# A change to a kernel

A Trainium2 kernel in Tile. Each change is traced through the code before it is run; then its result is given, and at the end why.

## The inputs

From the reference program:

~~~python
D_MODEL = 2048
BATCH = 1
SEQ = 1024
DEPTH = 1
DEC_BATCH = 8
DEC_SEQ = 8
PAST_LEN = 4096
PAGE_SIZE = 128
D_MIX = D_MODEL
HEAD_DIM_A = 64
D_A = (3 * D_MIX) // 8
H_A = D_A // HEAD_DIM_A
D_B = D_MIX // 4
G_B = 4
C_B = D_B // G_B
CHUNK_B = 128
D_C = D_MIX - D_A - D_B
DH_C = 128
H_C = D_C // DH_C
CHUNK_C = 128
CONV_W = 4
PATTERNS = ((128, 1), (512, 4), (2048, 16))
WIN_MAX = 2048
BLK_A = 128
N_BUCKETS = 32
MAX_DIST = 2048
EPS = 1e-6
_SIZES = (D_A, D_A, D_A, D_A, D_B, D_B, D_B, 2 * D_C, D_C, D_C, D_C, H_C, H_C)
D_IN = sum(_SIZES)
SPLIT_IDX = tuple(int(s) for s in np.cumsum(_SIZES)[:-1])
kernel_name = 'hybrid_dilated_gmlp_mlstm_decoder_step'
_first_inputs = setup_inputs
_narrow_inputs = setup_inputs
~~~

The reference program's inputs, by name, type and shape:

~~~text
x_prompt: float32 [1, 1024, 2048]
x_sample: float32 [8, 8, 2048]
c_prompt: float32 [1, 2048]
c_sample: float32 [8, 2048]
cache_k_win: float32 [1, 8, 2048, 12, 64]
cache_v_win: float32 [1, 8, 2048, 12, 64]
state_conv: float32 [1, 8, 3, 1536]
state_C: float32 [1, 8, 6, 128, 128]
state_n: float32 [1, 8, 6, 128]
state_m: float32 [1, 8, 6]
rel_bias: float32 [32, 12]
norm_g: float32 [1, 2048]
ada_w: float32 [1, 2048, 6144]
ada_b: float32 [1, 6144]
w_in: float32 [1, 2048, 8460]
qn_g: float32 [1, 64]
kn_g: float32 [1, 64]
sgu_g: float32 [1, 512]
sgu_w: float32 [1, 4, 128, 128]
sgu_b: float32 [1, 4, 128]
conv_w: float32 [1, 4, 1536]
conv_b: float32 [1, 1536]
f_bias: float32 [1, 6]
i_bias: float32 [1, 6]
hn_g: float32 [1, 768]
w_out: float32 [1, 2048, 2048]
~~~

## The kernel

This version passes the check below. Parts that the changes do not touch are left out, as marked.

~~~python
import math
from collections import deque
from contextlib import ExitStack
import numpy as np
import concourse.bass as bass
import concourse.tile as tile
from concourse import mybir
FT = mybir.dt.float32
FR = mybir.dt.float32r
I32 = mybir.dt.int32
AF = mybir.ActivationFunctionType
OP = mybir.AluOpType
AX = mybir.AxisListType
D = 2048
NPR = 1024
NB = 8
NT = 8
NSM = NB * NT
TOK = NPR + NSM
CH = ((0, 384), (384, 384), (768, 320))
BLK = ((0, 128, 256), (0, 128, 256), (0, 128, 192))
KT = 16
HA, HC, GB = 12, 6, 4
# ... lines 24 to 46 left out
_FIELDS = (
    ("ident", 128), ("cmask", 128), ("bcmask", 64), ("bc01", 64), ("bm01", 8), ("half", 32), ("low", 1), ("ones", 1),
# ... lines 49 to 57 left out
class Weights:
# ... lines 59 to 62 left out
    def dma_to(self, j):
        while self.nd <= min(j, len(self.jobs) - 1):
            src, nk = self.jobs[self.nd]
            t = self.pool.tile([128, 512], FT, tag="wraw", name="wraw", bufs=4)
            d = t[:, :nk * 128]
            self.nc.sync.dma_start(d.rearrange("p (j c) -> p j c", j=2) if len(src.shape) == 3 else d, src)
            self.raw[self.nd] = t
            self.nd += 1
    def split_to(self, j):
        while self.ns <= min(j, len(self.jobs) - 1):
            self.low(self.high(), self.nc.gpsimd)
    def high(self):
        self.dma_to(self.ns)
        n = self.jobs[self.ns][1] * 128
        raw = self.raw.pop(self.ns)
        wh = self.pool.tile([128, 512], FR, tag="wh", name="wh", bufs=4)
        wl = self.pool.tile([128, 512], FR, tag="wl", name="wl", bufs=4)
        self.nc.scalar.copy(wh[:, :n], raw[:, :n])
        self.parts[self.ns] = (wh, wl)
        self.ns += 1
        return raw, wh, wl, n
    def low(self, x, eng):
        raw, wh, wl, n = x
        eng.tensor_tensor(wl[:, :n], raw[:, :n], wh[:, :n].bitcast(FT), op=OP.subtract)
    def get(self, ahead=True):
        j = self.n
        self.n += 1
        if ahead:
            self.split_to(j + 2)
            self.dma_to(j + 5)
        return self.parts.pop(j)
def body(tc, I, O):
    nc = tc.nc
    V, S, T, G, SP = nc.vector, nc.scalar, nc.tensor, nc.gpsimd, nc.sync
    stack = ExitStack()
    PS = bass.MemoryType.PSUM
    def pool(name, st=None, **kw):
        return (st or stack).enter_context(tc.tile_pool(name=name, **kw))
# ... lines 101 to 105 left out
    ev = pool("ev", ph1, bufs=1)
    bgs = ExitStack()
    bgp = pool("bgp", bgs, bufs=1, space=PS)
    def slot(name, dt=FT):
        return up.tile([128, TOK], dt, tag="s", name=name)
    def et(name="e"):
        return ev.tile([128, 388], FT, tag="e", name=name, bufs=7)
    def bank(name="bg"):
        return bgp.tile([128, 512], FT, tag="bg", name=name, bufs=4)
    skew = tc.dram_tile([HA, 128, LB], FT, name="skew")
    bvec = tc.dram_tile([HA, LB], FT, name="bvec")
    vbD = tc.dram_tile([GB, 128, TOK], FT, name="vbD")
    qD = tc.dram_tile([6, 128, NPR], FT, name="qD")
    zD = tc.dram_tile([6, 128, TOK], FT, name="zD")
    yD = tc.dram_tile([KT, 128, TOK], FT, name="yD")
    ngD = tc.dram_tile([HC, TOK], FT, name="ngD")
    wcD = tc.dram_tile([HC, 16], FT, name="wcD")
    oD = tc.dram_tile([KT, 128, TOK], FT, name="oD")
# ... lines 124 to 126 left out
    state = {"acc": 0.0, "rate": 1.0}
    def later(f, n=3):
        stores.append([n, f])
    def step(q):
        while q:
            try:
                next(q[0])
# ... lines 134 to 145 left out
    def tick():
        age()
        step(hp)
        state["acc"] += state["rate"]
        while state["acc"] >= 1.0:
            state["acc"] -= 1.0
            step(lp)
    def weave(*gens):
        gens = deque(gens)
        while gens:
            g = gens.popleft()
            try:
                next(g)
                gens.append(g)
# ... lines 160 to 166 left out
    SP.dma_start(cst, I["cst"])
# ... lines 168 to 173 left out
    def rsqrt(out, a, p, shape, tag):
        t = ev.tile([128, 32], FT, tag="rs", name="rs", bufs=2)
# ... lines 176 to 179 left out
        V.tensor_scalar(out.bitcast(I32), a.bitcast(I32), -0.5, 1597463007.0, op0=OP.mult, op1=OP.add)
        for _ in range(3):
            V.tensor_tensor(t, out, out, op=OP.mult)
            V.scalar_tensor_tensor(t, t, -0.5, a, op0=OP.mult, op1=OP.mult)
            V.scalar_tensor_tensor(out, t, 1.5, out, op0=OP.add, op1=OP.mult)
    NST = 4
    win, wout = I["win"], I["wout"]
    def wsrc(t, i, k0, nk):
        return t[i, :, k0 * 128:(k0 + nk) * 128]
    jobs = []
    for g in range(8):
        for j in range(0, NST, 2):
            jobs.append((win[j:j + 2, :, 256 * g:256 * g + 256].rearrange("j p c -> p j c"), 4))
    for j in range(NST, len(TILES)):
        for q in range(4):
            jobs.append((wsrc(win, j, 4 * q, 4), 4))
    KA = list(range(10, 16)) + list(range(6, 10))
    KB = list(range(6))
    for dm in range(KT):
        jobs += [(wsrc(wout, dm, k0, nk), nk) for k0, nk in ((10, 4), (14, 2), (6, 4))]
    for dm in range(KT):
        jobs += [(wsrc(wout, dm, k0, nk), nk) for k0, nk in ((0, 4), (4, 2))]
    W = Weights(nc, wp, jobs)
    def products(ps, n, wh, wl, rows, t0, first, last):
        for i, (rh, rl) in enumerate(rows):
            a = slice(i * 128, (i + 1) * 128)
            T.matmul(ps[:, :n], wh[:, a], rh[:, t0:t0 + n], start=first and i == 0, stop=False)
            T.matmul(ps[:, :n], wh[:, a], rl[:, t0:t0 + n], start=False, stop=False)
            T.matmul(ps[:, :n], wl[:, a], rh[:, t0:t0 + n], start=False, stop=last and i == len(rows) - 1)
    ND9 = 9
    gate = cp.tile([128, KT, ND9], FT, name="gate")
    knew = cp.tile([128, 2, 2, NSM], FT, name="knew")
    qg8 = cp.tile([128, 1], FT, name="qg8")
    V.tensor_scalar(qg8, C("qg"), 0.125, None, op0=OP.mult)
    st0 = ExitStack()
    s0 = pool("start", st0, bufs=1)
    def big(name, p=128):
        return s0.tile([p, TOK], FT, tag="big", name=name, bufs=5)
    def token_sums(ps, sq, first, last):
        for c, (t0, n) in enumerate(CH):
            T.matmul(ps[32 * c:32 * c + 32, :n], C("ones").to_broadcast([128, 32]), sq[:, t0:t0 + n], start=first,
                     stop=last, skip_group_check=True)
# ... lines 222 to 228 stand in the diff
            T.transpose(ps[:, 96 * j:96 * j + 96], t[:96, 128 * j:128 * j + 128], ident[:96, :96])
        T.transpose(ps[:, 192:256], t[:64, 256:384], ident[:64, :64])
        T.transpose(ps[:, 256:288], t[64:96, 192:320], ident[64:96, 64:96])
        ss, rs = et("ss")[:, 0:9], et("rs9")[:, 0:9]
        V.tensor_scalar(ss.rearrange("p (c j) -> p j c", c=3), ps[:, :288].rearrange("p (j c x) -> p j c x", j=3, c=3)[:, :, :, 0],
                        1.0 / n, EPS, op0=OP.mult, op1=OP.add)
        rsqrt(rs, ss, 128, (128, 9), "r")
        for _ in range(wait):
            yield
        for c, (t0, n) in enumerate(CH):
            ps = bank("rb")
            for j, o in enumerate(BLK[c]):
                T.transpose(ps[:, o:o + 128], rs[:, 3 * c + j:3 * c + j + 1].to_broadcast([128, 128]), ident)
            S.copy(out[:, t0:t0 + n], ps[:, :n])
            yield
    csp = s0.tile([128, KT, 32], FT, name="csp")
    G.memset(csp, 0.0)
    c9 = csp[:, :, 0:ND9]
    craw, ctt = (et(x)[:, :KT * ND9].rearrange("p (k r) -> p k r", k=KT) for x in ("craw", "ctt"))
    SP.dma_start(craw, I["cT"])
# ... lines 249 to 278 stand in the diff
                j = 2 * i + r
                T.matmul(ps[32 * j:32 * j + 32, :], csp[:, 4 * s_ + j, :], t[:, r, :], start=(s_ == 0), stop=(s_ == 3),
                         skip_group_check=True)
        used[0] += 2
    def ada_half(k):
        ps = bank("ad")
        for s_ in range(4):
            t = adr.popleft()
            for r in range(4):
                T.matmul(ps[32 * r:32 * r + 32, 0:256], csp[:, 4 * s_ + r, :], t[:, r, :], start=(s_ == 0), stop=(s_ == 3),
                         skip_group_check=True)
            used[0] += 1
            if s_ < 3:
# ... lines 292 to 298 stand in the diff
        for i in range(n):
            S.copy(t[i], ps[:, 256 * i:256 * i + 256])
        return t
    def ada_turn(t):
        ps = bank("at")
        n = 2 * len(t)
        for r in range(n):
            T.transpose(ps[:, 128 * r:128 * r + 128], t[r // 2][:, 128 * (r % 2):128 * (r % 2) + 128], ident)
        s = ev.tile([128, 4, ND9], FT, tag="ads", name="ads", bufs=2)
# ... lines 308 to 333 stand in the diff
        m = md[:, :nk]
        V.tensor_tensor(m[:, :, 0, :], a4[:, :, 0, :], row("adab", k), op=OP.add)
# ... lines 336 to 398 stand in the diff
            for r in range(4):
                V.tensor_scalar(gate[:, k + r, :], ads[:, r, :],
                                C("adab", 2 * KT + k + r, 2 * KT + k + r + 1), None, op0=OP.add)
        yield
    def bias_vectors():
        parts = ((gt("oc"), 0, TOK), (gp.tile([128, LB - TOK], FT, name="oc2"), TOK, LB))
        for t, a, b in parts:
            SP.dma_start(t[0:32, :b - a], I["onehot"][:, a:b])
            SP.dma_start(t[64:64 + HA, :b - a], I["cadd"][:, a:b])
        for _ in range(12):
            yield
        while hp:
            yield
        for t, a, b in parts:
            for o in range(0, b - a, 512):
                n = min(512, b - a - o)
                ps = bank("bv")
                T.matmul(ps[:HA, :n], C("rel", rows=32), t[0:32, o:o + n], start=True, stop=True)
                v = t[64:64 + HA, o:o + n]
                V.tensor_tensor(v, ps[:HA, :n], v, op=OP.add)
                yield
            later(lambda t=t, a=a, b=b: SP.dma_start(bvec[:, a:b], t[64:64 + HA, :b - a]))
        for _ in range(6):
            yield
        SP.dma_start(skew[:, 0:8], bvec[:, None, :].to_broadcast([HA, 8, LB]))
        for h in range(HA):
            for _ in range(4):
                yield
            SP.dma_start(skew[h, 8:128], bvec[h:h + 1].to_broadcast([120, LB]))
        yield
    def big(name, p=128):
        return s0.tile([p, TOK], FT, tag="big", name=name, bufs=5)
    ifw = []
    def gate_weights():
        raw = s0.tile([128, 1024], FT, tag="ad", name="ifr", bufs=4)
        SP.dma_start(raw[:, :512], I["wif"])
        w = s0.tile([128, KT, 2, 32], FR, tag="ad", name="ifw", bufs=4)
        r3 = raw[:, :512].rearrange("p (k c) -> p k c", k=KT)
        S.copy(w[:, :, 0, :], r3)
        V.tensor_tensor(w[:, :, 1, :], r3, w[:, :, 0, :].bitcast(FT), op=OP.subtract)
        ifw.append(w)
# ... lines 440 to 470 stand in the diff
            for j in range(NST):
# ... lines 472 to 525 stand in the diff
    def column(j, handler, during=None):
        ps = [None] * 3
        for q in range(4):
            wh, wl = W.get()
            for c, (t0, n) in enumerate(CH):
                if q == 0:
                    ps[c] = mm.tile([128, 512], FT, tag="mm", name="mm")
                products(ps[c], n, wh, wl, [(hH[k], hL[k]) for k in range(4 * q, 4 * q + 4)], t0, q == 0, q == 3)
                if q == 3:
                    handler(c, ps[c], t0, n)
                tick()
            if during is not None:
                during(q)
    col = {x: i for i, x in enumerate(TILES)}
    nat = cp.tile([128, 9, 4, HC], FT, name="nat")
    wcb = cp.tile([128, HC, 16], FT, name="wcb")
    s_m = cp.tile([HC, NB], FT, name="smt")
    p_m = cp.tile([HC, 1], FT, name="pmt")
    ift = []
    def gate_column():
        ift.append(big("ift"))
        R, w = ift[0], ifw[0]
        for c, (t0, n) in enumerate(CH):
            ps = mm.tile([128, 512], FT, tag="mm", name="mm")
            for k in range(KT):
                T.matmul(ps[0:64, :n], w[:, k].rearrange("p s c -> p (s c)"), hH[k][:, t0:t0 + n], start=(k == 0),
                         stop=False, skip_group_check=True)
                T.matmul(ps[0:32, :n], w[:, k, 0, :], hL[k][:, t0:t0 + n], start=False, stop=(k == KT - 1),
                         skip_group_check=True)
            S.copy(R[0:64, t0:t0 + n], ps[0:64, :n])
    def gates_prep():
        R = ift[0]
        for c, (t0, n) in enumerate(CH):
            ps = bank("if")
            T.matmul(ps[:38, :n], C("gif", rows=64), R[0:64, t0:t0 + n], start=True, stop=True)
            S.copy(R[:38, t0:t0 + n], ps[:38, :n])
            yield
        ig, lf, t2, bh = (big(x, HC) for x in ("ig", "lf", "t2", "bh"))
        mt = slot("mt")[:HC]
        m9 = s0.tile([HC, 3, NB, 9], FT, name="m9")
        mp = s0.tile([HC, 3, 16], FT, name="mp")
        S.activation(ig, R[0:HC, :], AF.Identity, bias=C("ifb", rows=HC))
        S.activation(lf, R[32:32 + HC, :], AF.Identity, bias=C("ifb", rows=HC, r0=32))
        S.activation(t2, lf, AF.Abs)
        S.activation(t2, t2, AF.Exp, scale=-1.0)
        V.tensor_scalar(t2, t2, 1.0, None, op0=OP.add)
        S.activation(t2, t2, AF.Ln)
        yield
        V.scalar_tensor_tensor(lf, lf, 0.0, t2, op0=OP.min, op1=OP.subtract)
        G.memset(t2, 1.0)
        G.memset(t2[:, :NPR].rearrange("p (c t) -> p c t", t=128)[:, :, 0:1], 0.0)
        G.memset(t2[:, NPR:].rearrange("p (c t) -> p c t", t=NT)[:, :, 0:1], 0.0)
        V.tensor_tensor_scan(bh, t2, lf, 0.0, op0=OP.mult, op1=OP.add)
# ... lines 579 to 581 left out
        V.tensor_copy(m9[:, 0, :, 1:], lf[:, NPR:].rearrange("p (b t) -> p b t", b=NB))
        V.tensor_copy(m9[:, 1, :, 0:1], C("m0", rows=HC)[:, :, None])
        V.tensor_copy(m9[:, 1, :, 1:], ig[:, NPR:].rearrange("p (b t) -> p b t", b=NB))
        V.tensor_tensor_scan(m9[:, 2].rearrange("p b t -> p (b t)"), m9[:, 0].rearrange("p b t -> p (b t)"),
                             m9[:, 1].rearrange("p b t -> p (b t)"), 0.0, op0=OP.add, op1=OP.max)
        V.tensor_copy(mt[:, NPR:].rearrange("p (b t) -> p b t", b=NB), m9[:, 2, :, 1:])
# ... lines 588 to 594 left out
        V.tensor_tensor(ng, bh, mt, op=OP.subtract)
        V.tensor_copy(mp[:, 1, 0:8], ng[:, :NPR].rearrange("p (c t) -> p c t", t=128)[:, :, 127])
        V.tensor_copy(mp[:, 1, 8:], ng[:, NPR:].rearrange("p (c t) -> p c t", t=NT)[:, :, 7])
# ... lines 598 to 604 left out
        V.tensor_tensor(R[0:HC], ig, bh, op=OP.subtract)
        for view, k, sl in ((slice(0, NPR), 128, slice(0, 8)), (slice(NPR, TOK), NT, slice(8, 16))):
            def v3(x):
                return x[:, view].rearrange("p (c t) -> p c t", t=k)
            sh = [HC, 8, k]
            V.tensor_tensor(v3(t2), v3(R[0:HC]), mp[:, 1, sl][:, :, None].to_broadcast(sh), op=OP.add)
            V.tensor_tensor(v3(bh), v3(ng), mp[:, 0, sl][:, :, None].to_broadcast(sh), op=OP.add)
# ... lines 612 to 617 left out
        for b0, nb in ((0, 4), (4, 4)):
            ps = bank("nt")
# ... lines 620 to 624 left out
        ps = bank("nt")
# ... lines 626 to 630 left out
    def h_va(p):
        def nat_v(c, t, n):
            yield
            ps = bank("vn")
# ... lines 635 to 640 left out
            S.copy(o[:, :128 * full], ps[:, :128 * full])
            r0 = CH[c][0]
# ... lines 643 to 645 left out
            if n % 128:
                S.copy(o[:NSM, 128 * full:128 * full + 128], ps[:NSM, 128 * full:128 * full + 128])
                later(lambda: SP.dma_start(O["s_v"][:, 128 * p:128 * p + 128], o[:NSM, 128 * full:128 * full + 128]))
            yield
        def f(c, ps, t0, n):
# ... lines 651 to 653 left out
            S.copy(t[:, :n], ps[:, :n])
            hp.append(nat_v(c, t, n))
        return f
    gate_column()
    lp.append(weave(gates_prep(), ada_gates()))
# ... lines 659 to 664 left out
    sel = pool("qk", bgs, bufs=1).tile([96, 3, 128], FR, name="sel")
    t = et("sel")
    SP.dma_start(t[:96, :128], I["sel"][:96])
    V.memset(sel.bitcast(FT), 0.0)
    for c in range(3):
        r = slice(32 * c, 32 * c + 32)
        V.tensor_copy(sel[r, c, :], t[r, :128])
    def rms(cc, g, emit):
        yield
        ps = bank("rq")
        for c, (t0, n) in enumerate(CH):
            T.matmul(ps[32 * c:32 * c + 32, :n], C("half"), cc[c][1][:, :n], start=True, stop=True, skip_group_check=True)
# ... lines 677 to 689 left out
        yh, yc = (ev.tile([128, 388], FR, tag="e", name=x, bufs=7)[:96, :384] for x in ("yh", "yc"))
        yield
        S.copy(yh, y)
        yield
        V.scalar_tensor_tensor(yc, y, C("low", rows=96), yh.bitcast(FT), op0=OP.mult, op1=OP.subtract)
        yield
        for c, (t0, n) in enumerate(CH):
            raw = cc[c][0]
            ps = bank("rb")
# ... lines 699 to 703 left out
    def h_qka(p, isk):
        qd, i = divmod(p, 2)
        def emit(c, t, t0, n):
# ... lines 707 to 715 left out
            for h in range(2):
                a = slice(64 * h, 64 * h + 64)
                o = 16 * i + 8 * h
                V.tensor_copy(qst_[0][a, qd % 2, i, :, o:o + 8], t[a, npr:n].rearrange("p (b t) -> p b t", b=NB))
        cc = []
        def f(c, ps, t0, n):
            if c == 0:
                drain(hp)
            raw, sq = et("raw"), et("sq")
            S.copy(raw[:, :n], ps[:, :n])
            S.activation(sq[:, :n], ps[:, :n], AF.Square)
            cc.append((raw, sq))
            if c == 2:
                hp.append(rms(cc, C("kg") if isk else qg8, emit))
# ... lines 730 to 738 left out
    sconv = mp_.tile([128, 12, NB, 3], FT, name="sconv")
    SP.dma_start(sconv, I["sconv"])
    pcv = mp_.tile([128, 12, 3], FT, name="pcv")
    pnt = mp_.tile([128, HC], FT, name="pnt")
    snt = mp_.tile([128, HC, NB], FT, name="snt")
    mt_ = {}
    def mtile(name, bufs):
        return mp_.tile([128, TOK], FT, tag=name, name=name, bufs=bufs)
    def h_v(h):
        def f(c, ps, t0, n):
            if c == 0:
                mt_["v", h] = mtile("vT", 2)
            S.copy(mt_["v", h][:, t0:t0 + n], ps[:, :n])
# ... lines 752 to 768 left out
    def h_qk(h, isk):
        m = h + HC * isk
        keep = {}
        def f(c, ps, t0, n):
# ... lines 773 to 781 left out
            S.copy(R[:, 3:3 + npr], ps[:, :npr])
            keep["R"] = R
            if c == 2:
                Rs = ev.tile([128, NB, 11], FT, tag="Rs", name="Rs", bufs=1)
                S.copy(Rs[:, :, 3:], ps[:, npr:n].rearrange("p (b t) -> p b t", b=NB))
            u, t = et("u"), et("t")
            S.activation(u[:, :npr], R[:, 0:npr], AF.Identity, scale=cw[:, m, 0:1], bias=cb[:, m:m + 1])
# ... lines 789 to 791 left out
            if c == 2:
                V.tensor_copy(pcv[:, m, :], R[:, npr:npr + 3])
                V.tensor_copy(Rs[:, :, 0:3], sconv[:, m])
                us = u[:, npr:n].rearrange("p (b t) -> p b t", b=NB)
                V.tensor_scalar(us, Rs[:, :, 0:NT], cw[:, m, 0:1], cb[:, m:m + 1], op0=OP.mult, op1=OP.add)
                for j in range(1, 4):
                    V.scalar_tensor_tensor(us, Rs[:, :, j:j + NT], cw[:, m, j:j + 1], us, op0=OP.mult, op1=OP.add)
# ... lines 799 to 802 left out
    def small(name, shape, bufs=2):
        return mp_.tile(shape, FT, tag=name, name=name, bufs=bufs)
    def mlstm(h):
        vT, gT, qT, kT = (mt_.pop((x, h)) for x in "vgqk")
        for _ in range(3):
            yield
        ngm = slot("ngm")
        SP.dma_start(ngm, dap(ngD, h * TOK, [[0, 128], [1, TOK]]))
        c0 = []
        for i in range(2):
            c0.append(mp_.tile([128, 4, 129], FT, tag="c0", name="c0", bufs=2))
            SP.dma_start(c0[i][:, :, 0:128], I["C0"][h, :, 4 * i * 128:(4 * i + 4) * 128].rearrange("k (b v) -> k b v", b=4))
        yield
        V.tensor_tensor(ngm[:, :NPR].rearrange("p (c t) -> p c t", t=128),
                        ngm[:, :NPR].rearrange("p (c t) -> p c t", t=128),
                        C("cmask")[:, None, :].to_broadcast([128, 8, 128]), op=OP.add)
# ... lines 819 to 826 left out
        def first(c, p):
            a = slice(128 * c, 128 * c + p)
            b1 = bank("b1")
# ... lines 830 to 833 left out
        def second(c, p, b1):
# ... lines 835 to 837 left out
            a = slice(128 * c, 128 * c + p)
            S.activation(E[:p, :p], ngm[:p, a], AF.Exp, bias=nat[:p, c, 0, h:h + 1])
# ... lines 840 to 854 left out
        for c in range(8):
            tmp = None
            if c:
                b2 = bank("b2")
# ... lines 859 to 864 left out
            b3 = bank("b3")
# ... lines 866 to 875 left out
            if c == 6:
                qm = et("qm")
                G.memset(qm[:, :320], 0.0)
                G.tensor_copy(qm[:, :320].rearrange("p (i j x) -> p i j x", i=2, j=4)[:, :, :, 0:NT],
# ... lines 880 to 886 left out
        b2 = bank("b2")
        for j in range(4):
            for i in range(2):
                T.matmul(b2[32 * i:32 * i + 32, 0:129], qm[:, 160 * i + 32 * j:160 * i + 32 * j + 32], c0[i][:, j, :],
                         start=(j == 0), stop=(j == 3), skip_group_check=True)
# ... lines 892 to 894 left out
        kv = ev.tile([128, 388], FR, tag="e", name="kvp", bufs=7)
        kwh, vns, kwl = kv[:, 0:128], kv[:, 128:256], kv[:, 256:384]
        S.copy(kwh[:p], kw[:p])
        S.copy(kwh[p:], kw[:p])
        S.copy(vns[:p], vn[:p, :128])
        yield
        b3 = bank("b3")
        T.matmul(b3[:p, 0:129], A[:p, :p], vn[:p], start=True, stop=True)
        T.matmul(b3[:, 256:264], kw[:p], C("bm01", rows=p), start=True, stop=True)
        for r in (slice(0, p), slice(p, 128)):
            V.tensor_tensor(kwl[r], kw[:p], kwh[:p].bitcast(FT), op=OP.subtract)
        V.tensor_tensor(vns[p:], vn[:p, :128], vns[:p].bitcast(FT), op=OP.subtract)
# ... lines 907 to 910 left out
        for i in range(2):
            c = c0[i][:, :, 0:128]
            G.tensor_tensor(c, c, wcs[:, 4 * i:4 * i + 4][:, :, None].to_broadcast([128, 4, 128]), op=OP.mult)
            vm = mp_.tile([128, 4, 128], FR, tag="vm", name="vm", bufs=1)
            V.tensor_tensor(vm, vns.bitcast(FT)[:, None, :].to_broadcast([128, 4, 128]),
                            C("bm01", 4 * i, 4 * i + 4)[:, :, None].to_broadcast([128, 4, 128]), op=OP.mult)
            yield
            yield
            b3 = bank("b3")
# ... lines 920 to 930 left out
        V.tensor_tensor(sc, sc, em, op=OP.max)
        V.reciprocal(sc, sc)
        V.tensor_tensor(r2, sc, sc, op=OP.mult)
        V.tensor_tensor(r2, r2, ssq, op=OP.mult)
        V.tensor_scalar(r2, r2, 1.0 / 128, EPS, op0=OP.mult, op1=OP.add)
        rsqrt(den, r2, 128, (128, 9), "m")
        V.tensor_tensor(sc, sc, den, op=OP.mult)
        yield
        yield
        for g in range(2):
            for c in range(4 * g, 4 * g + 4):
                a = slice(128 * c, 128 * c + 128)
                S.activation(kT[:, a], kT[:, a], AF.Copy, scale=sc[:, c:c + 1])
            yield
        S.activation(nds, nds, AF.Copy, scale=sc[:NSM, 8:9])
        for g in range(2):
            b1 = bank("b1")
# ... lines 948 to 952 left out
        b1 = bank("b1")
# ... lines 954 to 958 left out
    for h in range(HC):
# ... lines 960 to 965 left out
        lp.append(mlstm(h))
# ... lines 967 to 979 left out
    SP.dma_start(wT, I["sguw"])
    SP.dma_start(wTs, I["sguws"])
    SP.dma_start(bbc, dap(I["sgub"], 0, [[0, 128], [128, GB], [1, 128]]))
    ms = {}
    def gt(name):
        return gp.tile([128, TOK], FT, tag="g", name=name, bufs=7)
    def sgu():
        G.affine_select(wT, wT, pattern=[[0, GB], [1, 128]], compare_op=OP.is_ge, fill=0.0, base=0,
                        channel_multiplier=-1)
        V.tensor_tensor(wTs, wTs, C("bc01", rows=NSM)[:, None, :].to_broadcast([NSM, GB, NSM]), op=OP.mult)
        vr = []
        for g in range(GB):
            vr.append(gt("vr"))
            SP.dma_start(vr[g], vbD[g])
        for _ in range(6):
            yield
        ps = bank("st")
        for g in range(GB):
            sq = gt("sqt")
            S.activation(sq, vr[g], AF.Square)
            yield
            token_sums(ps, sq, g == 0, g == GB - 1)
        rb = gt("rb")
        yield from token_rsqrt(ps, 512, rb, 3)
# ... lines 1004 to 1007 left out
        for g in range(GB):
            vn = gt("vnat")
            vs = gp.tile([NSM, 128], FT, tag="vs", name="vs", bufs=2)
            for i in range(2):
                ps = bank("vt")
                for j in range(4):
                    T.transpose(ps[:, 128 * j:128 * j + 128], vr[g][:, 512 * i + 128 * j:512 * i + 128 * j + 128], ident)
                S.copy(vn[:, 512 * i:512 * i + 512], ps)
                yield
            ps = bank("vt")
            T.transpose(ps[:NSM, 0:128], vr[g][:, NPR:], ident)
            S.copy(vs, ps[:NSM, 0:128])
            yield
            m = gt("m")
            for i in range(2):
                ps = bank("mx")
# ... lines 1024 to 1026 left out
                V.tensor_tensor(m[:, 512 * i:512 * i + 512].rearrange("p (j t) -> p j t", j=4),
                                ps.rearrange("p (j t) -> p j t", j=4),
                                bbc[:, g, None, :].to_broadcast([128, 4, 128]), op=OP.add)
                yield
            ps = bank("mx")
            T.matmul(ps[:, 0:NSM], vs, wTs[:, g, :], start=True, stop=True)
            V.tensor_tensor(m[:, NPR:].rearrange("p (b t) -> p b t", b=NB),
                            ps[:, 0:NSM].rearrange("p (b t) -> p b t", b=NB),
                            bbc[:, g, None, 0:NT].to_broadcast([128, NB, NT]), op=OP.add)
# ... lines 1036 to 1054 left out
    qst = slot("qst")[:, :1024].rearrange("p (q i b x) -> p q i b x", q=2, i=2, b=NB)
    G.memset(qst, 0.0)
    qst_.append(qst)
    lp.append(sgu())
    lp.append(bias_vectors())
# ... lines 1060 to 1072 left out
    def kv_dma(n):
        while kvn[0] < min(n, len(kv)):
            x, qd, hf, i = kv[kvn[0]]
            t = ap_.tile([128, 4, 512], FT, tag="k", name="kv", bufs=3)
            SP.dma_start(t, I[x][qd, hf, i].rearrange("p (b c) -> p b c", b=4))
            kvq.append(t)
# ... lines 1079 to 1083 left out
    def sample(qd):
# ... lines 1085 to 1090 left out
        for b in range(4):
            a = slice(32 * b, 32 * b + 32)
# ... lines 1093 to 1097 left out
        for _ in range(4 if qd else 8):
            yield
        V.tensor_tensor(bt[:, 0:768].rearrange("p (a c) -> p a c", c=8), bA[:, :, None].to_broadcast([128, 96, 8]),
                        C("mA")[:, None, :].to_broadcast([128, 96, 8]), op=OP.add)
        for hf in range(2):
# ... lines 1103 to 1105 left out
            for i in range(5):
                k = kv_get()
                if i % 2 == 0:
                    ps = bank("sq")
                o = 256 * (i % 2)
                for x in range(2):
                    for b in range(4):
                        T.matmul(ps[32 * b:32 * b + 32, o:o + 256], qst[:, qd % 2, x, 4 * hf + b, :],
                                 k[:, b, 256 * x:256 * x + 256], start=(x == 0), stop=(x == 1), skip_group_check=True)
                w = 512
                if i == 4:
                    w = 264
                    for x in range(2):
                        for b in range(4):
                            t = NT * (4 * hf + b)
                            T.matmul(ps[32 * b:32 * b + 32, 256:264], qst[:, qd % 2, x, 4 * hf + b, :],
                                     knew[:, qd % 2, x, t:t + NT], start=(x == 0), stop=(x == 1), skip_group_check=True)
# ... lines 1123 to 1130 left out
            S.activation(sm, sm, AF.Exp, bias=mx[:, 3:4], accum_out=mx[:, 4:5])
# ... lines 1132 to 1134 left out
            V.tensor_tensor(s64.rearrange("p (b t) -> p b t", b=NB), sm[:, None, 1280:].to_broadcast([128, NB, NT]),
                            C("mN", 8 * hf, 8 * hf + 8)[:, :, None].to_broadcast([128, NB, NT]), op=OP.mult)
            yield
            yield
            def turn(j):
                ps = bank("sT")
                pt = ap_.tile([128, 256], FT, tag="pt", name="pt", bufs=3)
                if j == 5:
                    T.transpose(ps[:NSM, 0:128], s64, ident)
                    S.copy(pt[:NSM, :128], ps[:NSM, :128])
                else:
# ... lines 1146 to 1148 left out
                    S.copy(pt, ps[:, :256])
                return pt
            os_ = bank("os")
# ... lines 1152 to 1154 left out
            for i in range(5):
                v = kv_get()
                for x in range(2):
                    for b in range(4):
                        T.matmul(os_[32 * b:32 * b + 32, :256], pts[i][:, 128 * x + 32 * b:128 * x + 32 * b + 32],
                                 v[:, b, 256 * x:256 * x + 256], start=(i == 0 and x == 0), stop=False,
                                 skip_group_check=True)
# ... lines 1162 to 1165 left out
            for b in range(4):
                T.matmul(os_[32 * b:32 * b + 32, :256], pts[5][:NSM, 32 * b:32 * b + 32], vn, start=False, stop=True,
                         skip_group_check=True)
            ost = ap_.tile([128, 256], FT, tag="pt", name="ost", bufs=3)
            S.copy(ost, os_[:, :256])
            yield
            ps = bank("ot")
            for i in range(2):
                T.transpose(ps[:, 128 * i:128 * i + 128], ost[:, 128 * i:128 * i + 128], ident)
            ob = ap_.tile([128, 2, 4, NT], FT, tag="ob", name="ob", bufs=1)
            for i in range(2):
                o4 = ps[:, 128 * i:128 * i + 128].rearrange("p (b h t) -> p b h t", b=4, h=4)
                for h in range(2):
                    a = slice(64 * h, 64 * h + 64)
# ... lines 1180 to 1192 left out
    for qd in range(2):
        lp.append(sample(qd))
# ... lines 1195 to 1197 left out
    lp.append(sample(2))
    yH, yL = {}, {}
    raws, zs = {}, {}
    def fetch_y(k):
        raws[k] = slot("yraw")
# ... lines 1203 to 1206 left out
    def load_y(k, eng=V):
# ... lines 1208 to 1210 left out
        yH[k], yL[k] = slot("yH", FR), slot("yL", FR)
        S.copy(yH[k], raw)
        eng.tensor_tensor(yL[k], raw, yH[k].bitcast(FT), op=OP.subtract)
# ... lines 1214 to 1237 left out
    def prep(hd):
# ... lines 1239 to 1241 left out
        kr = slot("kr")
        for s_ in range(2):
            SP.dma_start(kr[64 * s_:64 * s_ + 64, :NPR], O["p_k"][64 * hd:64 * hd + 64, :])
        qr = slot("qr")
        for s_ in range(2):
            SP.dma_start(qr[64 * s_:64 * s_ + 64, :NPR], qD[p, 64 * i:64 * i + 64, :])
        e["bt"] = tp.tile([128, 1152], FT, tag="bt", name="btab", bufs=2)
        SP.dma_start(e["bt"], dap(skew, hd * 128 * LB + 127, [[LB - 1, 128], [1, 1152]]))
        vr = slot("vr")
        SP.dma_start(vr[:, :NPR].rearrange("k (b d) -> k b d", d=128),
                     O["p_v"][:, 128 * p:128 * p + 128].rearrange("(b k) d -> k b d", k=128))
        for _ in range(1 if hd else 8):
            yield
        kd, kl = slot("kd", FR), slot("kl", FR)
        S.copy(kd[:, :NPR], kr[:, :NPR])
        E.tensor_tensor(kl[:, :NPR], kr[:, :NPR], kd[:, :NPR].bitcast(FT), op=OP.subtract)
        e["kd"], e["kl"] = kd, kl
        yield
        qs = slot("qs", FR)
        S.copy(qs[:, :NPR], qr[:, :NPR])
        E.tensor_tensor(qs[64:128, :NPR], qr[64:128, :NPR], qs[64:128, :NPR].bitcast(FT), op=OP.subtract)
# ... lines 1263 to 1375 left out
    def attention():
# ... lines 1377 to 1379 left out
        while scoring is not None or tq or vq or due:
            if vq and vq[0][0] <= clk[0]:
                e, m, po, j, pH, pL = vq.popleft()[1]
                if j == 0:
                    po.append(aps.tile([128, 512], FT, tag="a", name="o", bufs=5))
# ... lines 1385 to 1409 left out
    def residual(x, c, ps, t0, n, dm):
# ... lines 1411 to 1413 left out
        if c == 2:
# ... lines 1415 to 1417 left out
            x3 = x[:, NPR:].rearrange("p (b t) -> p b t", b=NB)
            V.tensor_tensor(x3, x3, u, op=OP.add)
    def project(pieces, src, dst):
        for dm in range(KT):
# ... lines 1422 to 1424 left out
            for q, (k0, nk) in enumerate(pieces):
                wh, wl = W.get()
# ... lines 1427 to 1460 left out
    mult = (d <= 128) * 1.0 + ((d % 4 == 0) & (d <= 512)) + ((d % 16 == 0) & (d <= 2048))
# ... lines 1462 to 1521 left out
    tiles = []
# ... lines 1523 to 1594 left out
~~~

## The check

Each version is built for the chip and then run in the instruction-level simulator with its race detector on. The run must end, and the outputs must be finite and agree with the reference within bounds. A version can fail by a data race, a semaphore race, a deadlock, NaN or inf, wrong values, a read of memory that it has not written, or a refusal by the build. The simulator fills memory that was never written with NaN and refuses most reads of bytes that still belong to an earlier tile. Tile gives a tile its slot at its first write; tiles of one tag take their slots in the order in which the code first writes them, while other ready work may be reordered; a deadlock over slots is found when the kernel is built.

## Change 1, to the kernel above

~~~diff
--- before.py
+++ after.py
@@ -222,7 +222,7 @@
     def token_rsqrt(ps, n, out, wait):
         t = et("ts")
         S.copy(t[0:64, :384], ps[0:64, :384])
-        S.copy(t[64:96, :320], ps[64:96, :320])
+        V.tensor_copy(t[64:96, :320], ps[64:96, :320])
         yield
         ps = bank("tr")
         for j in range(2):
@@ -249,30 +249,31 @@
     S.activation(ctt, craw, AF.Tanh, scale=0.5)
     V.tensor_scalar(craw, craw, 0.5, None, op0=OP.mult)
     V.scalar_tensor_tensor(c9, ctt, 1.0, craw, op0=OP.add, op1=OP.mult)
-    xs = []
-    for k in range(KT):
-        x = slot("x")
-        SP.dma_start(x, I["xT"][k])
-        xs.append(x)
+    NRAW = 3
+    xs = [None] * KT
+    def xload(a, b):
+        for k in range(a, b):
+            xs[k] = slot("x")
+            SP.dma_start(xs[k], I["xT"][k])
     adr = deque()
     ada_n = [0]
     def ada_dma(n):
         while ada_n[0] < min(n, 12 * 8):
             g, i = divmod(ada_n[0], 8)
+            own = g > 4 or i < 4
+            t = s0.tile([128, 1024], FT, tag="ad", name="ad", bufs=4) if own else slot("ad")[:, :1024]
             if g == 0:
                 h, i = divmod(i, 4)
-                t = s0.tile([128, 4, 256], FT, tag="ad", name="ad", bufs=4) if h == 0 else \
-                    slot("ad")[:, :1024].rearrange("p (k c) -> p k c", k=4)
+                t = t.rearrange("p (k c) -> p k c", k=4)
                 SP.dma_start(t, I["adaw"][0].rearrange("p (k c) -> p k c", k=KT)[:, 4 * i:4 * i + 4, 256 * h:256 * h + 256])
             else:
-                t = s0.tile([128, 2, 512], FT, tag="ad", name="ad", bufs=4) if g > 1 else \
-                    slot("ad")[:, :1024].rearrange("p (k c) -> p k c", k=2)
+                t = t.rearrange("p (k c) -> p k c", k=2)
                 SP.dma_start(t, I["adaw"][g, :, 1024 * i:1024 * i + 1024].rearrange("p (k c) -> p k c", k=2))
             adr.append(t)
             ada_n[0] += 1
     used = [0]
     def ada_set(ps, s_):
-        ada_dma(max(20, used[0] + 4))
+        ada_dma(used[0] + (8 if used[0] < 36 else 4))
         for i in range(2):
             t = adr.popleft()
             for r in range(2):
@@ -292,7 +293,7 @@
                 yield
         t = ada_sum(ps, 1)
         yield
-        md01.extend(modulation(k, 1, ada_turn(t)))
+        md[k] = modulation(k, 1, ada_turn(t))[0]
         yield
     def ada_sum(ps, n=2):
         t = [et("at")[:, :256] for _ in range(n)]
@@ -308,26 +309,36 @@
         V.tensor_reduce(s[:, :n], ps[:, :128 * n].rearrange("p (r q x) -> p r x q", r=n, q=4)[:, :, 0:ND9, :], axis=AX.X,
                         op=OP.add)
         return s
+    xload(0, 1)
+    W.dma_to(0)
     ada_dma(4)
     W.dma_to(1)
-    md01 = []
-    ps = bank("st")
-    for k in range(KT):
+    xload(1, 2)
+    ada_dma(12)
+    xload(2, 4)
+    W.dma_to(3)
+    ada_dma(16)
+    md = [None] * KT
+    mds = slot("md")
+    ssum = mds[:, 18 * KT:18 * KT + NST * ND9].rearrange("p (j r) -> p j r", j=NST)
+    sts = bank("st")
+    def square(k):
         sq = slot("sq")
         if k % 2:
             V.tensor_tensor(sq, xs[k], xs[k], op=OP.mult)
         else:
             S.activation(sq, xs[k], AF.Square)
-        token_sums(ps, sq, k == 0, k == KT - 1)
-    ada_dma(16)
+        return sq
+    def sums(k, sq):
+        token_sums(sts, sq, k == 0, k == KT - 1)
     rbc = s0.tile([128, TOK], FT, tag="big", name="rbc", bufs=5)
-    root = token_rsqrt(ps, D, rbc, 1)
-    next(root)
-    hH, hL = [], []
+    root = token_rsqrt(sts, D, rbc, 1)
+    hH, hL = [None] * KT, [None] * KT
+    rH, rL, sh = {}, {}, {}
     def scaled(k):
         G.tensor_tensor(xs[k], xs[k], rbc, op=OP.mult)
     def modulation(k, nk, ads):
-        md = ev.tile([128, 2, 2, ND9], FT, tag="md", name="md", bufs=2)
+        md = mds[:, 36 * (k // 2):36 * (k // 2) + 36].rearrange("p (k s r) -> p k s r", k=2, s=2)[:, k % 2:]
         a4 = ads.rearrange("p (k s) r -> p k s r", k=2)[:, :nk]
         def row(name, k0):
             return C(name, k0, k0 + nk)[:, :, None].to_broadcast([128, nk, ND9])
@@ -336,63 +347,115 @@
         V.tensor_tensor(m[:, :, 1, :], a4[:, :, 1, :], row("adab", KT + k), op=OP.add)
         V.scalar_tensor_tensor(m[:, :, 1, :], m[:, :, 1, :], 1.0, row("ng", k), op0=OP.add, op1=OP.mult)
         return [md[:, i] for i in range(nk)]
-    def modulate(k, md, t0=0, t1=TOK):
+    def per_batch(x, k, row, op):
+        x3 = x[:, NPR:].rearrange("p (b t) -> p b t", b=NB)
+        V.tensor_tensor(x3, x3, md[k][:, row, 1:9][:, :, None].to_broadcast([128, NB, NT]), op=op)
+    def raw_high(k, c):
+        t0, n = CH[c]
+        x = xs[k]
+        if c == 0:
+            rH[k] = slot("rH", FR)
+        a = slice(t0, min(t0 + n, NPR))
+        V.tensor_scalar(x[:, a], x[:, a], md[k][:, 1, 0:1], None, op0=OP.mult)
+        if c == 2:
+            per_batch(x, k, 1, OP.mult)
+        S.copy(rH[k][:, t0:t0 + n], x[:, t0:t0 + n])
+    def raw_low(k, c):
+        t0, n = CH[c]
+        if c == 0:
+            rL[k] = slot("rL", FR)
+        a = slice(t0, t0 + n)
+        V.tensor_tensor(rL[k][:, a], xs[k][:, a], rH[k][:, a].bitcast(FT), op=OP.subtract)
+    def shift_parts(k):
+        sh[k] = ev.tile([128, 2, ND9], FR, tag="sh", name="sh", bufs=4)
+        S.copy(sh[k][:, 0], md[k][:, 0])
+        V.tensor_tensor(sh[k][:, 1], md[k][:, 0], sh[k][:, 0].bitcast(FT), op=OP.subtract)
+    def shift_sums(g, w):
+        ps = bank("ss")
+        for j in range(NST):
+            wh, wl = w[j // 2]
+            for i in range(2):
+                a = slice(256 * (j % 2) + 128 * i, 256 * (j % 2) + 128 * i + 128)
+                s2 = sh[2 * g + i].rearrange("p a b -> p (a b)")
+                T.matmul(ps[:, 32 * j:32 * j + 18], wh[:, a], s2, start=(i == 0), stop=False, skip_group_check=True)
+                T.matmul(ps[:, 32 * j:32 * j + 9], wl[:, a], s2[:, 0:9], start=False, stop=(i == 1), skip_group_check=True)
+        p3 = ps[:, :128].rearrange("p (j c) -> p j c", j=NST)
+        if g == 0:
+            V.tensor_copy(ssum, p3[:, :, 0:9])
+        else:
+            V.tensor_tensor(ssum, ssum, p3[:, :, 0:9], op=OP.add)
+        V.tensor_tensor(ssum, ssum, p3[:, :, 9:18], op=OP.add)
+    def high(k, t0=0, t1=TOK, fused=False):
         x = xs[k]
         if t0 == 0:
-            hH.append(slot("hH", FR))
+            hH[k] = slot("hH", FR)
         a = slice(t0, min(t1, NPR))
-        V.scalar_tensor_tensor(x[:, a], x[:, a], md[:, 1, 0:1], rbc[:, a], op0=OP.mult, op1=OP.mult)
-        S.activation(hH[k][:, a], x[:, a], AF.Identity, bias=md[:, 0, 0:1])
+        if fused:
+            V.scalar_tensor_tensor(x[:, a], x[:, a], md[k][:, 1, 0:1], rbc[:, a], op0=OP.mult, op1=OP.mult)
+        S.activation(hH[k][:, a], x[:, a], AF.Identity, bias=md[k][:, 0, 0:1])
         if t1 == TOK:
-            x3 = x[:, NPR:].rearrange("p (b t) -> p b t", b=NB)
-            V.tensor_tensor(x3, x3, md[:, 1, 1:9][:, :, None].to_broadcast([128, NB, NT]), op=OP.mult)
-            V.tensor_tensor(x[:, NPR:], x[:, NPR:], rbc[:, NPR:], op=OP.mult)
-            V.tensor_tensor(x3, x3, md[:, 0, 1:9][:, :, None].to_broadcast([128, NB, NT]), op=OP.add)
+            if fused:
+                per_batch(x, k, 1, OP.mult)
+                V.tensor_tensor(x[:, NPR:], x[:, NPR:], rbc[:, NPR:], op=OP.mult)
+            per_batch(x, k, 0, OP.add)
             S.copy(hH[k][:, NPR:], x[:, NPR:])
-    def modulate_low(k, md, t0=0, t1=TOK):
+    def low(k, t0=0, t1=TOK):
         if t0 == 0:
-            hL.append(slot("hL", FR))
+            hL[k] = slot("hL", FR)
         a = slice(t0, min(t1, NPR))
-        V.scalar_tensor_tensor(hL[k][:, a], xs[k][:, a], md[:, 0, 0:1], hH[k][:, a].bitcast(FT), op0=OP.add,
+        V.scalar_tensor_tensor(hL[k][:, a], xs[k][:, a], md[k][:, 0, 0:1], hH[k][:, a].bitcast(FT), op0=OP.add,
                                op1=OP.subtract)
         if t1 == TOK:
             V.tensor_tensor(hL[k][:, NPR:], xs[k][:, NPR:], hH[k][:, NPR:].bitcast(FT), op=OP.subtract)
-    def modulate_scaled(k, md):
+    def high_scaled(k):
         x = xs[k]
-        hH.append(slot("hH", FR))
-        V.tensor_scalar(x[:, :NPR], x[:, :NPR], md[:, 1, 0:1], md[:, 0, 0:1], op0=OP.mult, op1=OP.add)
-        x3 = x[:, NPR:].rearrange("p (b t) -> p b t", b=NB)
-        V.tensor_tensor(x3, x3, md[:, 1, 1:9][:, :, None].to_broadcast([128, NB, NT]), op=OP.mult)
-        V.tensor_tensor(x3, x3, md[:, 0, 1:9][:, :, None].to_broadcast([128, NB, NT]), op=OP.add)
+        hH[k] = slot("hH", FR)
+        V.tensor_scalar(x[:, :NPR], x[:, :NPR], md[k][:, 1, 0:1], md[k][:, 0, 0:1], op0=OP.mult, op1=OP.add)
+        per_batch(x, k, 1, OP.mult)
+        per_batch(x, k, 0, OP.add)
         S.copy(hH[k], x)
     def low_scaled(k):
-        hL.append(slot("hL", FR))
+        hL[k] = slot("hL", FR)
         V.tensor_tensor(hL[k], xs[k], hH[k].bitcast(FT), op=OP.subtract)
     def ada_group(g):
         ps = bank("ad")
         for s_ in range(4):
             ada_set(ps, s_)
-            if s_ < 3:
+            if s_ < 3 and (g < 8 or s_ % 2):
                 yield
+                if g >= 8:
+                    ada_dma(used[0] + 4)
+                    yield
         t = ada_sum(ps)
         yield
         ads = ada_turn(t)
-        if g == 1:
-            md01.extend(modulation(2, 2, ads))
+        if g < 8:
+            ks = (2 * g, 2 * g + 1)
+            md[2 * g:2 * g + 2] = modulation(2 * g, 2, ads)
+        if g <= NRAW:
+            for c, (t0, n) in enumerate(CH):
+                for k in ks:
+                    if g < NRAW:
+                        raw_high(k, c)
+                    else:
+                        high(k, t0, t0 + n, True)
+                for k in ks:
+                    if g < NRAW:
+                        raw_low(k, c)
+                    else:
+                        low(k, t0, t0 + n)
+                if c < 2:
+                    yield
+            if g < NRAW:
+                for k in ks:
+                    shift_parts(k)
         elif g < 8:
-            md = modulation(2 * g, 2, ads)
-            for k in range(2):
-                if g == 2:
-                    modulate(2 * g + k, md[k])
-                else:
-                    modulate_scaled(2 * g + k, md[k])
+            for k in ks:
+                high_scaled(k)
                 yield
-            for k in range(2):
-                if g == 2:
-                    modulate_low(2 * g + k, md[k])
-                else:
-                    low_scaled(2 * g + k)
-                if k == 0:
+            for k in ks:
+                low_scaled(k)
+                if k % 2 == 0:
                     yield
         else:
             k = 4 * (g - 8)
@@ -440,31 +503,15 @@
     accs = [big(f"acc{j}") for j in range(NST)]
     groups = [ada_group(g) for g in range(8)]
     halves = [ada_half(k) for k in range(2)]
-    next(halves[0])
-    next(root)
-    for _ in range(2):
+    W.split_to(0)
+    sums(0, square(0))
+    for _ in range(5):
         next(halves[0])
-    next(root)
-    next(halves[0])
-    next(root)
-    next(halves[0])
-    lows = [W.high()]
-    next(root)
-    def high(ks, c):
-        t0, n = CH[c]
-        for k in ks:
-            modulate(k, md01[k], t0, t0 + n)
-    def low(ks, c):
-        t0, n = CH[c]
-        for k in ks:
-            modulate_low(k, md01[k], t0, t0 + n)
+    W.split_to(1)
     for c in range(3):
-        high((0,), c)
-        if c < 2:
-            W.low(lows[c], V)
-        if c == 0:
-            lows.append(W.high())
-        low((0,), c)
+        raw_high(0, c)
+        raw_low(0, c)
+    shift_parts(0)
     w0 = [W.get(False), W.get(False)]
     for k in range(2):
         for c, (t0, n) in enumerate(CH):
@@ -472,54 +519,106 @@
                 ps = mm.tile([128, 512], FT, tag="mm", name="mm")
                 wh, wl = w0[j // 2]
                 o = 256 * (j % 2) + 128 * k
-                products(ps, n, wh[:, o:], wl[:, o:], [(hH[k], hL[k])], t0, True, True)
+                products(ps, n, wh[:, o:], wl[:, o:], [(rH[k], rL[k])], t0, True, True)
                 a = accs[j][:, t0:t0 + n]
                 if k == 0:
                     S.copy(a, ps[:, :n])
                 else:
                     V.tensor_tensor(a, a, ps[:, :n], op=OP.add)
                 u = NST * c + j
-                if k == 0 and u in (0, 2, 4, 6, 7):
+                if k == 0 and u in (2, 5, 8, 11):
                     next(halves[1])
-                if k == 0 and u in (8, 9, 10):
-                    high((1,), u - 8)
-                if k == 0 and u in (9, 10, 11):
-                    low((1,), u - 9)
-                if (k, u) in ((0, 9), (1, 1), (1, 4), (1, 6), (1, 7)):
+                if k == 1 and u in (3, 7):
                     next(groups[1])
-                if k == 1 and u in (8, 9, 10):
-                    high((2, 3), u - 8)
-                if k == 1 and u in (9, 10, 11):
-                    low((2, 3), u - 9)
-                if (k, u) in ((0, 10), (1, 5)):
-                    W.split_to(2 + k)
         if k == 0:
-            W.dma_to(5)
+            sums(1, square(1))
+            next(halves[1])
+            for c in range(3):
+                raw_high(1, c)
+                raw_low(1, c)
+            shift_parts(1)
+    sq2, sq3 = square(2), square(3)
+    shift_sums(0, w0)
+    sums(2, sq2)
+    sums(3, sq3)
+    W.split_to(3)
+    ada_dma(20)
+    xload(4, 6)
+    W.dma_to(5)
+    ada_dma(24)
+    xload(6, KT)
+    W.dma_to(7)
+    for _ in range(3):
+        next(groups[1])
     AT = [{0: (1,), 3: (1,), 5: (1,), 6: (1,), 7: (1, 2), 8: (1,), 10: (2,)} for _ in range(8)]
-    AT[1] = {0: (1,), 2: (1,), 3: (1,), 5: (1,), 6: (1,), 7: (1,), 8: (1,), 9: (1, 2), 11: (2,)}
+    AT[1] = {1: (0, 1), 3: (1,), 4: (0,), 7: (1,), 10: (1,), 11: (1,)}
+    AT[2] = {1: (0,), 4: (0,), 9: (1,), 11: (1,)}
+    AT[3] = {1: (0, 1), 3: (1,), 4: (0,), 5: (1,), 7: (1,), 8: (1,), 9: (1,), 10: (1,), 11: (1, 2)}
+    AT[4] = {0: (1,), 2: (1,), 4: (1,), 6: (1,), 7: (1,), 8: (1,), 9: (1, 2), 11: (2,)}
     AT[6] = {0: (1,), 2: (1,), 4: (1,), 5: (1,), 7: (1,), 8: (1,)}
+    STAT = {(1, 5): (4,), (1, 6): (5,), (2, 0): (6, 7), (2, 1): (8,), (2, 2): (9,), (2, 3): (10,), (2, 4): (11,),
+            (2, 5): (12,), (2, 6): (13,), (2, 7): (14,), (2, 8): (15,)}
+    SCALED = {(3, 0): 8, (3, 2): 9, (3, 6): 10, (3, 9): 11, (4, 0): 0, (4, 3): 12, (4, 6): 13, (4, 9): 1,
+              (5, 1): 14, (5, 4): 15, (5, 6): 2, (5, 9): 3, (6, 0): 4, (6, 3): 5}
+    HIGH = {(5, 1): 0, (5, 3): 1, (6, 1): 2, (6, 3): 3, (7, 1): 4, (7, 3): 5}
+    LOW = {(5, 9): 0, (5, 11): 1, (6, 6): 2, (6, 9): 3, (7, 3): 4, (7, 5): 5}
+    waiting = []
     for g in range(1, 8):
-        units = [(j, c) for c in range(3) for j in range(NST)] if g == 1 else [(j, c) for j in range(NST) for c in range(3)]
+        units = [(j, c) for c in range(3) for j in range(NST)] if g <= NRAW else [(j, c) for j in range(NST) for c in range(3)]
+        hh = [(rH[k], rL[k]) if g < NRAW else (hH[k], hL[k]) for k in (2 * g, 2 * g + 1)]
         w = {}
         for u, (j, c) in enumerate(units):
             if j // 2 not in w:
-                w[j // 2] = W.get()
+                w[j // 2] = W.get(g > NRAW)
             wh, wl = w[j // 2]
             a = slice(256 * (j % 2), 256 * (j % 2) + 256)
             t0, n = CH[c]
+            acc = accs[j][:, t0:t0 + n]
+            if g == NRAW:
+                V.tensor_tensor(acc, acc, rbc[:, t0:t0 + n], op=OP.mult)
             ps = mm.tile([128, 512], FT, tag="mm", name="mm")
-            products(ps, n, wh[:, a], wl[:, a], [(hH[k], hL[k]) for k in (2 * g, 2 * g + 1)], t0, True, True)
-            V.tensor_tensor(accs[j][:, t0:t0 + n], accs[j][:, t0:t0 + n], ps[:, :n], op=OP.add)
+            products(ps, n, wh[:, a], wl[:, a], hh, t0, True, True)
+            if g != NRAW:
+                V.tensor_tensor(acc, acc, ps[:, :n], op=OP.add)
+            else:
+                m = min(n, NPR - t0)
+                V.scalar_tensor_tensor(acc[:, :m], ps[:, :m], ssum[:, j, 0:1], acc[:, :m], op0=OP.add, op1=OP.add)
+                if m < n:
+                    V.tensor_tensor(acc[:, m:], acc[:, m:], ps[:, m:n], op=OP.add)
+                    a3 = acc[:, m:].rearrange("p (b t) -> p b t", b=NB)
+                    V.tensor_tensor(a3, a3, ssum[:, j, 1:9][:, :, None].to_broadcast([128, NB, NT]), op=OP.add)
+            for k, sq in waiting:
+                sums(k, sq)
+            waiting = [(k, square(k)) for k in STAT.get((g, u), ())]
             for d in AT[g].get(u, ()):
                 if g + d < 8:
                     next(groups[g + d])
-            if g < 6 and u in ((8, 11) if g == 1 else (1, 4)):
-                scaled(2 * g + 4 + (u in (4, 11)))
+            if g < NRAW and u in (5, 8):
+                W.split_to(2 * g + 2 + (u - 5) // 3)
+            if g == 2 and u in (9, 11):
+                next(root)
+            if g == NRAW and u in (3, 6):
+                W.split_to(2 * g + 1 + u // 3)
+                W.dma_to(2 * g + 4)
+            if (g, u) in SCALED:
+                scaled(SCALED[g, u])
+            if (g, u) in HIGH:
+                high(HIGH[g, u])
+            if (g, u) in LOW:
+                low(LOW[g, u])
             if g == 6 and u == 11:
                 gate_weights()
             age()
             if g == 7 and c == 2:
                 later(lambda j=j: SP.dma_start(vbD[j], accs[j]), 2)
+        if g < NRAW:
+            shift_sums(g, w)
+        if g == 2:
+            next(groups[3])
+            next(groups[3])
+            for _ in range(3):
+                next(root)
+            next(groups[3])
     def ada_gates():
         for g in range(8, 12):
             yield from ada_group(g)
~~~

### Trace

1. Inventory, in diff order.
 - `token_rsqrt`: the second PSUM copy moves to Vector.
 - `xload` brings x in pieces; `ada_dma` divides tiles between tag "ad" (4 bufs) and `slot` (tag "s" of `up`).
 - `ada_half` now stores `md[k]`.
 - `mds = slot("md")` holds all modulation rows and `ssum`; the ev tag "md" is gone, and `sts` is the sum bank.
 - `raw_high`, `raw_low`, `shift_parts` and `shift_sums` are new: slots rH and rL, ev tag "sh" (4 bufs), bank "ss".
 - `high`, `low` and `high_scaled` are rewritten, and so is `ada_group`.
 - The main loop has new AT, STAT, SCALED, HIGH and LOW tables, new `W` calls and the acc scaling at g == 3.

2. Do generators run dry? `ada_group(g)` for g<=3 yields after sets 0, 1, 2, after `ada_sum`, after c=0 and c=1, and at the end: 7.
 - groups[1]: 2 + 3 before the loop, then (1,1) and (1,4): 7.
 - groups[2]: 5 in g=1 and 2 in g=2: 7.
 - groups[3]: 2, then 3 after g=2, then 2: 7.
 - Groups 4 to 7 allow 8. groups[4] gets u=1,3,5,7,8,9,10,11: 8. groups[5] gets 1+7, groups[6] 2+6, groups[7] 2+6.
 - halves[1] gets 4+1, root gets 2+3. All counts meet.

3. Does `adr` stay in consumer order? groups[3] makes its fourth pop after g=2, and groups[4] starts at (3,1). groups[5] starts at (3,11), after groups[4]'s fourth at (3,7). The order holds. Own "ad" tiles: at used=18, `ada_dma(26)` adds 24 and 25 beside 18 and 19, so 4. At used=34, 40 and 41 join 34 and 35, so 4. At (6,11), tiles 64 and 65 plus ifr and ifw give 4. This fits.

4. Is each square taken before x is overwritten? square(0) and square(1) precede their `raw_high`. Squares 2 and 3 precede the fifth next of groups[1]. Squares 4 and 5 at (1,5) and (1,6) precede (1,11); 6 and 7 at (2,0) precede groups[3]'s `high`. square(15) at (2,8) is summed in (2,9), before `next(root)`. The three later root steps finish rbc before `high(..., True)`. Closed.

5. Arithmetic. For k<6, accs gather W·(scale·x), then `acc *= rbc`, then `ssum` is added. x0 to x5 are scaled at (4,0),(4,9),(5,6),(5,9),(6,0),(6,3), each no later than its HIGH entry. Sample columns take the scale in `raw_high` at c=2 and the shift in `high`. The values agree with the old form.

6. `shift_sums` flags: `start=(i == 0)` clears the bank's bits for each j, but j is the outer loop, so j's columns are finished first. The Trainium skill states that only bits are cleared, not data. Columns 9:18 and 0:9 are written before they are read. Moving widths of 18 and 9 in float32r: the Trainium skill does not say that these are refused.

7. Weights: after `split_to(3)` and `dma_to(7)`, raw 4..7 fill 4 bufs. In g=1, wh holds 2,3,4,5; in g=2, 4,5,6,7; in g=3, 6,7,8,9. Jobs 0 and 1 finish at `shift_sums(0)`. No overflow. sh holds two tiles per group. `sts`, one group bank and one short bank stay below 4.

8. Tag "s": how many tiles are live in code order? Every hH and hL lives on to `gate_column` and `column`. `mds` is read by `low(5)`, at LOW (7,5).
 - Entering g=7, finished k are 6..15 and 0..3: 14 pairs = 28. x4 and x5 remain: 30. `mds`: 31.
 - (7,1): `high(4)` writes hH4: 32.
 - (7,3): `high(5)` writes hH5: 33. Then `low(4)` makes hL4 while x4 is still its input: 34.
 - x4 cannot leave before `low(4)` has run. x5 and `mds` cannot leave before `low(5)`, whose hL5 comes later in the tag. The 30 others wait for later columns.
 So 34 slots are required at once.

9. What did the old code need? In groups[7]: 28 for k 0..13, x14, x15, hH14, hH15, and hL14: 33. Its modulation rows lay in ev, tag "md". The changed peak is thus one above it. In g=6 the new code stays lower: at (6,7), 20 for ks 6..13 and 0,1, 2 for k=2, hH3, x3..x5, x14, x15, hH14, hH15, hL14 and mds make 32.

10. Is there a 34th slot? The `up` pool's bufs stand in lines left out, so it is bounded by bytes. 34 × 4352 = 147,968. "big": 5 × 4352 = 21,760. "ad": 4 × 4096 = 16,384. Weights: 12 × 2048 = 24,576. "e": 7 × 1552 = 10,864. csp: 2048. Subtotal 223,600.
 gate 576, knew 1024: 225,200. rs 256, ads 288, sh 288, Rs 352: 226,384. cst: the printed fields (128+128+64+64+8+32+1+1 = 426 columns) plus adab 48 and ng 16 give 490 columns, 1960 bytes: 228,344. nat 864 and wcb 384, both in cp: 229,592. m9 and mp add 864 + 192: 230,648.
 The Trainium skill gives 224 KiB active per partition, 229,376 bytes, before any scratch. With 34 slots the sum is over even that.

11. Check of that bound: the skill's usable figure after scratch is about 208 KiB = 212,992, and with 33 slots the sum is 226,296. The passing kernel evidently has more than that figure, so only the physical 229,376 serves as a limit. 33 fits under it and 34 does not, if pools open together are summed. The passing kernel's own peak of 33 makes bufs=33 consistent.

12. Could scheduling help? Tiles of one tag are first written in code order, so hL4 follows hH5. All 33 holders need either hL4 or hL5 to be written, or columns that read hL4. Reordering other work frees none of them. The cycle is: hL4 waits for a slot, and every slot waits on work at or behind hL4.

13. Weighing: generator counts, FIFO order, sums and weight buffers close. The remaining fault is the slot for `mds`, kept to (7,5), which raises the peak of tag "s" from 33 to 34 at (7,3). It would be met at build on every schedule. Residual doubt lies in the unseen bufs value. The forecast is a deadlock over slots.

Verdict before the run: it deadlocks (chance of passing: 14 in 100).

### Result

The version deadlocked.

~~~text
DeadlockException: Deadlock detected!
Tile ad_127 (needed by I-128, InstDMACopy from kernel.py::271) is waiting for a slot of tag 'ad' (without tag= or offset=, a tile's tag is its name) of pool 'start' (bufs=4); all of that tag's slots are held by ad_107, ad_109, ad_111, ad_113.
If the tiles on a line above must be live at the same time, raise bufs= for their tag or give some of them another tag.
  line 1671, in kernel: with tile.TileContext(nc) as tc:
~~~

## Trying a fix

`ad_127` is the fifth "ad" tile of `start`: with `own = g > 4 or i < 4`, `ada_dma(4)` takes all four slots (`ad_107` to `ad_113`) and `ada_dma(12)` asks for tile 8, loaded by I-128. Only `halves[0]` frees those, later. Likely the cycle closes through SP's order: x2, x3 and tiles 12 to 15 queue behind I-128; square(0)'s `sq` follows them in tag "s"; `sums(0)` writes `sts`, which precedes the half's bank in "bg". Step 3 starts at used=18 and misses this. Group 1 must stay in `slot`, as before, leaving the load order alone.
Steps 8 to 10 show a second overrun: `mds` makes 34 in tag "s", and bufs is likely 33. Only the shift rows of 4 and 5 are needed in g=7, so a spare "sh" tile can hold them.

~~~diff
--- before.py
+++ after.py
@@ -261,5 +261,5 @@
         while ada_n[0] < min(n, 12 * 8):
             g, i = divmod(ada_n[0], 8)
-            own = g > 4 or i < 4
+            own = g > 4 or (g != 1 and i < 4)
             t = s0.tile([128, 1024], FT, tag="ad", name="ad", bufs=4) if own else slot("ad")[:, :1024]
             if g == 0:
@@ -615,4 +615,8 @@
             shift_sums(g, w)
         if g == 2:
+            late = ev.tile([128, 2, ND9], FT, tag="sh", name="late", bufs=4)
+            for i in range(2):
+                V.tensor_copy(late[:, i], md[4 + i][:, 0])
+                md[4 + i] = late[:, i:i + 1]
             next(groups[3])
             next(groups[3])
~~~

Tiles 8 to 15 then lie in tag "s", where about 25 tiles are live before the x loads finish; the next own tiles, 16 to 19, come after the first half's matmuls. `late` takes a slot that `shift_sums(1)` has freed, and the last reader of `mds` becomes `low(3)` at (6,9), so the peak is 32 in g=6 and 33 in g=7. No space is added. Unseen bufs and the odd-width float32r products remain as doubts. Chance of passing: 71 in 100.

The patched version was refused by the build.

~~~text
DOES NOT COMPILE: (Matmult: I-399)Source Kernel "kernel:"File "kernel.py",line 381 [INTERNAL_ERROR] [NCC_IXCG864] ISA check failed
 6# 0x000055A73C20F59B in bin/walrus_driver
[cut]
~~~

### A second try, on top of the first

The slot deadlock is gone, and a fault that it hid now shows: the build passes slot allocation and the back end refuses Matmult I-399 at line 381. Counted from the diff's hunk start at 347, that line is the second `T.matmul` of `shift_sums`, `wl[:, a]` with `s2[:, 0:9]`. The message prints no broken rule, and its stack is cut. Line 380 has the same form, with 18 float32r columns, and is not the one named; the difference is the odd count of 9, about which step 6 was too easy. The repair needs an even moving width. Using all of `s2` gives the width of line 380, and the extra columns hold wl times the shift's low part, a true term of the product, which the sum over 9:18 already collects.

~~~diff
--- before.py
+++ after.py
@@ -379,5 +379,5 @@
                 s2 = sh[2 * g + i].rearrange("p a b -> p (a b)")
                 T.matmul(ps[:, 32 * j:32 * j + 18], wh[:, a], s2, start=(i == 0), stop=False, skip_group_check=True)
-                T.matmul(ps[:, 32 * j:32 * j + 9], wl[:, a], s2[:, 0:9], start=False, stop=(i == 1), skip_group_check=True)
+                T.matmul(ps[:, 32 * j:32 * j + 18], wl[:, a], s2, start=False, stop=(i == 1), skip_group_check=True)
         p3 = ps[:, :128].rearrange("p (j c) -> p j c", j=NST)
         if g == 0:
~~~

Both products of `shift_sums` then have 18 columns and one output range, so the refused form no longer occurs in it; the first product writes every column before the second adds to it. Sums stay W times shift, with one more small term. No tile or bank is added. What remains is whatever the simulator would find after the build: a race, or values out of bounds in the raw path. Chance of passing: 80 in 100.

The patched version passed the check.

Both refusals are gone; the patched version was not run on a chip. The patch cures the slot fault. Group 1's first four tiles give up "ad" for tag "s"; moving both `ada_dma(12)` and `ada_dma(16)` behind the five `next(halves[0])` was another place; `ada_dma(16)` left where it stands would itself ask for tile 8. The run confirms 18 columns where 9 were refused, but not that oddness is the rule. The `late` hunk rests on a guessed bufs of 33 and was not tested alone.

## Why change 1 failed

The rule behind the message: a tag with `bufs=4` can give a fifth tile a slot only after an earlier holder has had its last use, so that use must not depend on the fifth load. Before the change, group 1 went to `slot`, and no fifth own tile was asked for ahead of `halves[0]`. The message names the waiting tile and the four holders, not how `halves[0]` came to wait behind the fifth load; the way through SP's order, tag "s" and `sts` is inferred from the code.

The second fault comes from the back end, which prints no rule: it refused the float32r product over nine columns and accepted 18. `shift_sums` is new with the change.

On a chip. The build stops while the instructions are being ordered, so no program exists and nothing reaches a chip.

The trace in hindsight. Right outcome, wrong cause: the message names 'ad' of 'start', not tag "s". Step 3 decided it wrongly: "This fits" began at used=18, while at used=0 `ada_dma(12)` brings the own tiles asked for to eight, for four slots. Step 13's "The remaining fault is the slot for `mds`" is false for that reason.

Its peak of 34 against 33 recounts. But steps 10 to 12, which turn that peak into a deadlock, rested on a left-out `bufs` and assumed coexisting pools. Whether it is a fault stays open, also against the try's "show a second overrun": the patched version ends the use of `mds` earlier, and no run tried it without that.

Step 6 let the moving widths of 18 and 9 pass. The back end refused the nine-column product once the slot fault was gone; the patched version uses 18 in both.

To carry over. When a change moves prefetches earlier or reassigns tiles to a tag, count that tag's tiles from the first prefetch, before any consumer is traced, and follow which first writes in shared tags the consumers must wait behind.
